# A change to a kernel

A Trainium2 kernel in raw Bass. Each change is traced through the code before it is run; then its result is given, and at the end why.

## The inputs

From the reference program:

~~~python
D_MODEL = 1024
BATCH = 1
SEQ = 1024
DEPTH = 2
DEC_BATCH = 8
DEC_SEQ = 1
PAST_LEN = 2048
PAGE_SIZE = 128
N_A = (DEPTH + 1) // 2
N_B = DEPTH - N_A
A_HEADS = 4
A_INNER = D_MODEL
A_HDIM = A_INNER // A_HEADS
CONV_W = 4
A_CHUNK = 128
B_GROUPS = ((128, 1), (512, 4), (2048, 16))
N_GROUPS = len(B_GROUPS)
B_HEADS = 4
B_HDIM = D_MODEL // 8
B_WIDTH = B_HEADS * B_HDIM
B_BLOCK = 128
N_MEM = 256
M_HEADS = 4
M_HDIM = D_MODEL // 8
M_WIDTH = M_HEADS * M_HDIM
ROPE_THETA = 10000.0
EPS = 1e-6
A_IN = 3 * A_INNER + 2 * M_WIDTH
B_IN = N_GROUPS * B_WIDTH + B_WIDTH + 2 * M_WIDTH
KV_B = N_GROUPS * 2 * B_WIDTH
kernel_name = 'yoco_mlstm_dilated_attn_step'
~~~

The reference program's inputs, by name, type and shape:

~~~text
x_prompt: float32 [1, 1024, 1024]
x_sample: float32 [8, 1, 1024]
mem_prompt: float32 [1, 256, 1024]
state_conv: float32 [1, 8, 3, 1024]
state_C: float32 [1, 8, 4, 256, 256]
state_n: float32 [1, 8, 4, 256]
state_m: float32 [1, 8, 4]
cache_win0: float32 [8, 128, 2, 4, 128]
cache_win1: float32 [8, 512, 2, 4, 128]
cache_win2: float32 [8, 2048, 2, 4, 128]
cache_mem_kv: float32 [2, 8, 256, 2, 4, 128]
g_pre: float32 [2, 1024]
g_post: float32 [2, 1024]
w_in_a: float32 [1, 1024, 4096]
conv_w_a: float32 [1, 4, 1024]
conv_b_a: float32 [1, 1024]
w_q_a: float32 [1, 4, 256, 256]
w_k_a: float32 [1, 4, 256, 256]
w_v_a: float32 [1, 4, 256, 256]
w_if_a: float32 [1, 3072, 8]
b_if_a: float32 [1, 8]
g_hn_a: float32 [1, 1024]
skip_a: float32 [1, 1024]
w_out_a: float32 [1, 1536, 1024]
g_kv: float32 [1024]
w_kv_b: float32 [1024, 3072]
w_in_b: float32 [1, 1024, 3072]
w_out_b: float32 [1, 1024, 1024]
w_mkv: float32 [2, 1024, 1024]
~~~

## The kernel

This version passes the check below. Parts that the changes do not touch are left out, as marked.

~~~python
import itertools
from contextlib import ExitStack
import concourse.bass as bass
from concourse import mybir
F32 = mybir.dt.float32
BF16 = mybir.dt.bfloat16
ALU = mybir.AluOpType
ACT = mybir.ActivationFunctionType
AX = mybir.AxisListType
P = 128
T = 1024
NS = 8
W = T + NS
SEG = W // 3
D = 1024
KT = D // P
H = 4
# ... lines 18 to 31 left out
        self.sem, self.n = sem, 0
    def up(self, by=1):
        self.n += by
        return self.sem
def build(nc, a, o):
    with ExitStack() as ctx:
# ... lines 38 to 40 left out
        def sig(name):
            if name not in signals:
                signals[name] = Signal(ctx.enter_context(nc.semaphore(name)))
            return signals[name]
# ... lines 45 to 47 left out
        WK = sb("WK", [P, 8 * WT])
        SLOT = 1536
        NSLOT = 3
        RING = sb("RING", [P, NSLOT * SLOT])
        TRIG = sb("TRIG", [P, 2 * W])
        CST = sb("CST", [P, C_END])
        VEC = sb("VEC", [P, KT, NROW])
        XTRA = sb("XTRA", [P, NCH * 3 * CH])
# ... lines 56 to 59 left out
        SM = sb("SM", [P, 660])
        PS = ctx.enter_context(nc.psum_tensor("PS", [P, 8, 512], F32))
# ... lines 62 to 76 left out
        def big(i, lo=0, hi=W):
            return BIG[:, i * W + lo:i * W + hi]
        def ht(i, lo=0, hi=W):
            return HT[:, i * W + lo:i * W + hi]
        def wk(i, lo=0, hi=W):
            return WK[:, i * WT + lo:i * WT + hi]
        def seg3(ap):
            return ap.rearrange("p (b n) -> p b n", b=3)
# ... lines 85 to 91 left out
        UT = SM[:, 32:120].rearrange("p (j n) -> p j n", n=11)
# ... lines 93 to 96 left out
        COEF = SM[:, 132:132 + 96].rearrange("p (i k) -> p i k", k=3)
        CQ = SM[:, 228:292].rearrange("p (v i) -> p v i", v=2)
        HSS = SM[:, 312:344]
        STATS = SM[:, 360:552].rearrange("p (c g n) -> p c g n", c=8, g=3)
        SHARE = SM[:, 552:648].rearrange("p (c g h) -> p c g h", c=8, g=3)
        jobs, items = [], []
        def job(name, reader="act"):
            jobs.append((name, reader))
        def item(name, loads, release=None, kts=KT):
            items.append(dict(name=name, loads=loads, release=release, kts=kts))
        def tile_of(w, n0, kts=KT):
            return w[:, n0:n0 + P].rearrange("(k p) n -> p k n", p=P), kts * P
        def proj(name, w, n0, reader="act", kts=KT):
            job(name, reader)
            item(name, [tile_of(w, n0, kts)], ("job", name), kts)
        w_in_a, w_in_b, w_kv = a["w_in_a"][0], a["w_in_b"][0], a["w_kv_b"]
        for ft in range(KT):
            job(f"xt{ft}")
        for l in range(2):
# ... lines 116 to 135 stand in the diff
        job("rows_u")
        job("rows_s")
        proj("o0_1", w_in_a, D + P)
# ... lines 139 to 145 stand in the diff
            PAIRS.append((x, w_in_a, first, None))
        PA = len(PAIRS)
# ... lines 148 to 151 left out
        for x, first in (("zg", 3), ("qm", 4), ("zm", 5)):
            for h in (0, 2):
                PAIRS.append((x, w_in_b, (first * H + h) * P, ROW_GPRE + 1))
        JOB = {name: g for g, (name, _) in enumerate(jobs)}
        ITEM = {it["name"]: n for n, it in enumerate(items)}
# ... lines 157 to 163 stand in the diff
        def read_count(g):
            r = jobs[g][1]
            return r, sum(1 for _, x in jobs[:g + 1] if x == r)
        def read_of(name):
# ... lines 168 to 174 stand in the diff
        slot_loaded = [sig(f"ring{s}_loaded") for s in range(NSLOT)]
        loaded_at, n_loaded = [], [0] * NSLOT
# ... lines 177 to 182 stand in the diff
                return job_done.sem, done(v)
            return sig("memkv_steps").sem, v
        def load_item(sp, name):
            n = ITEM[name]
            it = items[n]
            if n >= NSLOT:
                sp.wait_ge(*released(n - NSLOT))
            at = (n % NSLOT) * SLOT
            for src, size in it["loads"]:
                dst = RING[:, at:at + size]
                if len(src.shape) == 3:
                    dst = dst.rearrange("p (k n) -> p k n", k=src.shape[1])
                sp.dma_start(dst, src).then_inc(slot_loaded[n % NSLOT].sem, 16)
                at += size
        def ring(name):
            at = (ITEM[name] % NSLOT) * SLOT
            return RING[:, at:at + SLOT]
        def weights_of(name):
            n = ITEM[name]
            return slot_loaded[n % NSLOT].sem, loaded_at[n]
# ... lines 203 to 219 left out
        def xt0(kt, lo=0, hi=W):
# ... lines 221 to 317 left out
                        act.wait_ge(sig("memkv_steps").sem, 2 * KT)
# ... lines 319 to 322 left out
                                  memory_rows(l, nt).rearrange("p b n -> p (b n)")).then_inc(sig("memkv_saved").sem, 16)
# ... lines 324 to 352 left out
        def stage0_dve(dve):
            dve.wait_ge(sig("memkv_steps").sem, KT)
# ... lines 355 to 358 left out
            for kt in range(KT):
                nc.vector.scalar_tensor_tensor(out=ht(kt), in0=xt0(kt), scalar=vec(ROW_GPRE, kt), in1=wk(7),
# ... lines 361 to 373 stand in the diff
            def u(j):
# ... lines 375 to 389 stand in the diff
                        for kt in range(2):
                            ub = ub_of(2 * h + kt)
# ... lines 392 to 398 stand in the diff
            pe.wait_ge(*slot_free("gates"))
            pe.wait_ge(*read_of("v3_1"))
# ... lines 401 to 426 left out
            last.then_inc(job_done.up(), 1)
            pe_proj(pe, "o0_1", ht)
        def stage1_act(act):
            def evac_u(j):
                act.wait_ge(job_done.sem, done(f"u{j}"))
# ... lines 432 to 465 stand in the diff
                act.wait_ge(sig(f"xc{ub}_saved").sem, 32)
            nc.scalar.activation(SQC, tiles[:, :, :, T:W], ACT.Copy).then_inc(sig("sample_cols").up(), 1)
            def sigmoid0(e):
                act.wait_ge(job_done.sem, done(f"o0_{e}"))
                nc.scalar.activation(seg3(TRIG[:, e * W:(e + 1) * W]), slot3(f"o0_{e}"),
                                     ACT.Sigmoid).then_inc(job_read["act"].up(), 1)
# ... lines 472 to 497 left out
            nc.scalar.activation(QKVN[:, 0:512], PS[0:HP, s, :], ACT.Copy)
            nc.scalar.activation(QKVN[:, 512:768], PS[0:HP, s + 1, 0:256], ACT.Copy).then_inc(job_read["act"].up(), 1)
            act.wait_ge(sig("gate_rows_ready").sem, 2)
            nc.scalar.activation(RR[:, :, 1:3, :], RR[:, :, 1:3, :], ACT.Exp).then_inc(sig("rows_exp").up(), 1)
# ... lines 502 to 508 stand in the diff
                if j >= 4:
                    dve.wait_ge(job_done.sem, done(f"k{j // 2 - 2}_1"))
                    dve.wait_ge(sig(f"xc{ub}_saved").sem, 16)
                x = wk(4 + ub)
# ... lines 513 to 566 left out
        DD = WK[:, 6184:6440].rearrange("p (b n) -> p b n", b=2)
# ... lines 568 to 571 left out
        DEN = SM[:, 392:396].rearrange("p (b x) -> p b x", b=2)
# ... lines 573 to 576 left out
        def stage2_sp(sp):
# ... lines 578 to 581 left out
            for c in range(NCH):
                if c >= 3:
                    sp.wait_ge(sig("ct_done").sem, H * (c - 2))
                sp.dma_start(BS[:, c % 3].rearrange("p h x t -> p (h x t)"),
# ... lines 586 to 592 stand in the diff
# ... lines 593 to 600 left out
# ... lines 601 to 608 stand in the diff
# ... lines 609 to 611 left out
                nc.gpsimd.tensor_tensor(row, row, causal.unsqueeze(1).to_broadcast([P, H, CH]),
                                        ALU.add).then_inc(sig("rows_masked").up(), 1)
                if c == 2:
# ... lines 615 to 621 stand in the diff
# ... lines 622 to 630 left out
            h_sum(pool, "A", 1, T3), h_sum(pool, "A", 1, T4)
        def stage2_pe(pe):
            pe.wait_ge(*read_of("o0_1"))
# ... lines 634 to 640 stand in the diff
# ... lines 641 to 664 left out
                if 1 <= n <= NU:
# ... lines 666 to 682 left out
                    for kt in range(2):
                        last = nc.tensor.matmul(PS[:, 6 + kt, 0:257], KW[:, b, kt * P:(kt + 1) * P], VA[:, b, 0:257],
# ... lines 685 to 691 stand in the diff
# ... lines 692 to 775 left out
        def state_turn_pe(pe, h):
            pe.wait_ge(sig("ct_done").sem, NU - H + h + 1)
            for vt in range(2):
# ... lines 779 to 791 stand in the diff
# ... lines 792 to 807 left out
        def CTP(i, lo=0, hi=512):
            buf = state_buffer(i)
            return XTRA[:, 1024 * buf + lo:1024 * buf + hi] if buf < 3 else TRIG[:, lo:hi]
        def QWP(i, lo=0, hi=512):
            return CTP(i, 512 + lo, 512 + hi)
        def PRP(i):
            at = 512 * (i % 2)
            return RING[:, 2048 + at:2048 + at + 512] if i < EARLY_STATES else WK[:, 4128 + at:4128 + at + 512]
        STATES = 128 + 16 * (2 * H + 1)
# ... lines 817 to 822 stand in the diff
# ... lines 823 to 919 left out
        def pair_dve(dve, i):
# ... lines 921 to 923 left out
            if i < EARLY_STATES:
                dve.wait_ge(sig("prod_done").sem, i + 1)
                nc.vector.tensor_reduce(CQ[:, :, i:i + 1], PRP(i).rearrange(
                    "p (v k) -> p v k", v=2), AX.X, ALU.add).then_inc(sig("cq_done").up(), 1)
            dve.wait_ge(sig("c_decayed").sem, i + 1)
            for vt in range(2):
                c = CTP(i, vt * 256, (vt + 1) * 256)
# ... lines 931 to 937 stand in the diff
        KEYS_A, STEPS_A = 112, 116
        HELD = (2, 3), (8, 9), (20, 21), (3, 9)
        ZG = (4, 5), (14, 15), (4, 5), (4, 5)
# ... lines 941 to 947 left out
        def gated(u):
            return PAIRS[u // 2][0][1] in "oz"
# ... lines 950 to 953 left out
        def tiles2(t, lo=0, hi=W):
# ... lines 955 to 966 left out
# ... lines 967 to 974 stand in the diff
# ... lines 975 to 989 left out
                    sp.wait_ge(sig("memkv_saved").sem, 64)
# ... lines 991 to 1020 left out
        AVERAGED = PS[:, 3:6, 0:SEG]
# ... lines 1022 to 1050 left out
                yield from step_pe(pe, MEM_A, s)
# ... lines 1052 to 1062 stand in the diff
                act.wait_ge(sig("y_ready").sem, 2)
            if kind == "Ao3":
                act.wait_ge(sig("squares_summed").sem, 2)
                act.wait_ge(job_done.sem, done("var0"))
# ... lines 1067 to 1088 left out
        def gate_act(act, u):
            complete(act, u)
            z = tiles2(dest(u), ranges(u)[0], ranges(u)[2])
            nc.scalar.activation(z, z, ACT.Sigmoid if PAIRS[u // 2][0][1] == "o" else ACT.Silu)\
                .then_inc(sig("tables_applied").up(), 1)
        def layer_a_act(act):
            for h in range(2):
# ... lines 1096 to 1102 stand in the diff
                if x == 3:
# ... lines 1104 to 1111 stand in the diff
                        squares_act(act, h)
# ... lines 1113 to 1130 left out
            act.dma_start(OUT["A"].post, a["g_post"][0].partition_broadcast(P)).then_inc(sig("late_weights_loaded").sem, 16)
# ... lines 1132 to 1145 left out
        def head_dve(dve, x, h):
# ... lines 1147 to 1186 left out
            if n in (0, 2):
# ... lines 1188 to 1190 left out
                ins = nc.vector.tensor_tensor(big(6 * h + n), big(6 * h + n), big(ZG[h][n]), ALU.mult)
                if n == 1:
                    ins.then_inc(sig("y_ready").up(), 1)
# ... lines 1194 to 1205 stand in the diff
                    step_dve(dve, MEM_A, s)
# ... lines 1207 to 1217 left out
        def samples(name, nt, base, key, value, query, tiles, queries, prods, misc, free, new=None, bank=None,
                    scale=SCALE, by_tile=False):
# ... lines 1220 to 1239 left out
            return (len(SMP[name]["tiles"]) + (n - 2 * NS) // 4) if whole_group(name, n) else n % len(SMP[name]["tiles"])
        def key_tile(name, n):
            return LATE_KEYS[:, n - 2 * NS, :] if whole_group(name, n) else SMP[name]["tiles"][key_buffer(name, n)]
# ... lines 1243 to 1295 left out
                nb = len(c["tiles"])
# ... lines 1297 to 1360 left out
            nc.vector.tensor_scalar(cols[:, 0:1], cols[:, 0:1], c["scale"], None, ALU.mult).then_inc(sig("sample_max").up(), 1)
# ... lines 1362 to 1490 left out
        def memory_samples(name, l, base, order, tiles, queries, prods, q_row, free, bank=None, misc=TRIG[:, 0:1024]):
# ... lines 1492 to 1745 left out
        def block_products(pe, x, i, kts, after=lambda kt: None):
# ... lines 1747 to 2032 left out
            out_pe(pe, "A", free0, free1, (sig("out_weights_loaded").sem, 80), (sig("late_weights_loaded").sem, 128))
# ... lines 2034 to 2045 left out
        OUTR = WK[:, 7168:8208].rearrange("p (b n) -> p b n", b=2)
        ROWSTAT = WK[:, 8208:8240].rearrange("p (b n) -> p b n", b=4)
        KN = [PROB[:, x, :] for x in range(2)]
        VN = BIG[:, 8 * W:8 * W + 4096].rearrange("p (i n) -> p i n", i=8)
# ... lines 2050 to 2065 left out
        DEST_A = {"Azg0": ZG[0], "Azg1": ZG[1], "Azg2": ZG[2], "Azg3": ZG[3], "Ao1": HELD[1], "Ao2": HELD[2], "Ao3": HELD[3],
                  "Aqm01": (2, 8), "Aqm23": (14, 20), "Azm01": (3, 9), "Azm23": (15, 21)}
        DEST = {"v": 12, "zg": 12, "qm": 16, "zm": 4}
# ... lines 2069 to 2078 stand in the diff
        ORDER = ((A11, B11), (S2, T2), (A12, B21), (S3, T3), (S1, T1), (A22, T4), (S4, B22))
        NPROD = len(ORDER)
# ... lines 2081 to 2098 stand in the diff
            raw = pair_raw(p)
# ... lines 2100 to 2107 left out
        def h_block(layer, gi, t, k):
            lo, mid, hi = BOUNDS[layer][gi]
# ... lines 2110 to 2132 stand in the diff
                last = nc.vector.tensor_tensor(out, x, y, ALU.subtract)
            last.then_inc(sig("h_sums").up(), 1)
# ... lines 2135 to 2147 stand in the diff
                         w[:, n0:n0 + 2 * P].rearrange("(k p) n -> p k n", p=P)).then_inc(pair_loaded(p)[0], 16)
# ... lines 2149 to 2169 left out
        def sum_pair(pool, p):
            if p < PA:
                pool.wait_ge(*pair_loaded(p))
            elif p == PA:
                pool.wait_ge(*product_done(UA - 1, NPROD - 1))
            elif p >= PA + 2:
                pool.wait_ge(*scaled_by_act("pair", p))
            raw = pair_raw(p)
            a11, a12, a21, a22 = raw[:, 0:4, 0], raw[:, 4:8, 0], raw[:, 0:4, 1], raw[:, 4:8, 1]
            s2, s3, (s4, s4_last) = sums_of(p)
            s2, s3 = quads(s2), quads(s3)
            def then(ins):
                ins.then_inc(sig("pool_steps").up(), 1)
                pool.wait_ge(sig("pool_steps").sem, sig("pool_steps").n)
            parts = [slice(0, 2), slice(2, 4)] if p < PA else [slice(0, 4)]
            for k in parts:
                nc.gpsimd.tensor_tensor(s3[:, k], a11[:, k], a21[:, k], ALU.subtract)
            for k in parts:
                last = nc.gpsimd.tensor_tensor(a21[:, k], a21[:, k], a22[:, k], ALU.add)
            then(last)
            for k in parts:
                last = nc.gpsimd.tensor_tensor(s2[:, k], a21[:, k], a11[:, k], ALU.subtract)
            then(last)
            nc.gpsimd.tensor_tensor(quads(s4), a12[:, 0:3], s2[:, 0:3], ALU.subtract)
            nc.gpsimd.tensor_tensor(s4_last, a12[:, 3], s2[:, 3], ALU.subtract).then_inc(sig("weights_summed").up(), 1)
        def sum_pair_dve(dve, p, n):
            raw = pair_raw(p)
            a11, a12, a21, a22 = raw[:, 0:4, 0], raw[:, 4:8, 0], raw[:, 0:4, 1], raw[:, 4:8, 1]
# ... lines 2198 to 2204 stand in the diff
                return
            dve.wait_ge(step.sem, step.n)
            if n == 1:
                nc.vector.tensor_tensor(a21, a21, a22, ALU.add).then_inc(step.up(), 1)
            elif n == 2:
                nc.vector.tensor_tensor(s2, a21, a11, ALU.subtract).then_inc(step.up(), 1)
            else:
                nc.vector.tensor_tensor(quads(s4), a12[:, 0:3], s2[:, 0:3], ALU.subtract)
                nc.vector.tensor_tensor(s4_last, a12[:, 3], s2[:, 3], ALU.subtract).then_inc(sig("weights_summed").up(), 1)
# ... lines 2214 to 2219 left out
        def product_done(u, j):
            return sig("projections_done").sem, NPROD * u + j + 1
# ... lines 2222 to 2226 left out
        def complete(engine, u):
            engine.wait_ge(*summed(u, C12))
            engine.wait_ge(*copied(u, 1))
# ... lines 2230 to 2239 stand in the diff
        def step_slot(a, s):
# ... lines 2241 to 2297 left out
        FREE_B = [WK[:, 3072:3584], WK[:, 3584:4096], BIG[:, 23 * W + 24:23 * W + 536], XTRA[:, 2560:3072]]
# ... lines 2299 to 2492 left out
        def product_waits(pe, u, j):
# ... lines 2494 to 2509 left out
            elif j == 4 and u > 0:
                pe.wait_ge(*summed(u - 1, C12))
            elif j == 5:
# ... lines 2513 to 2519 stand in the diff
            a_bank, b_bank, c_bank = banks(u)
            bank = (a_bank, b_bank, a_bank, b_bank, c_bank, a_bank, c_bank)[j]
            s, t = ORDER[j]
            lo, mid, _ = ranges(u)
            product_waits(pe, u, j)
            for k in range(4):
                last = nc.tensor.matmul(PS[:, bank, 0:mid - lo], weight_block(u // 2, s, k), h_block(layer_of(u), u % 2, t, k),
                                        start=(k == 0 and j not in (2, 3, 6)), stop=(k == 3), skip_group_check=True)
                if k == 3:
                    last.then_inc(sig("projections_done").up(), 1)
                next(woven, None)
# ... lines 2531 to 2537 stand in the diff
                for _ in woven_pe(pe, x):
# ... lines 2539 to 2544 left out
            out_pe(pe, "B", free0, free1, (sig("out_weights_loaded").sem, 176), (sig("late_weights_loaded").sem, 176))
# ... lines 2546 to 2556 left out
        def query_rows_d_act(act, g):
# ... lines 2558 to 2567 left out
            for x, rows in enumerate((ROWS_QK[:, P:2 * P], ROWS_V)):
                for h in range(H):
                    act.dma_start(o[f"win{g}_s"][:, 0, x, h, :], rows[h * NS:(h + 1) * NS, :])\
# ... lines 2571 to 2577 stand in the diff
            kind = kind_of(u)
            act.wait_ge(*product_done(u, j))
            if u < UA:
                if j == 0 and u % 2 == 0:
                    first_copy_act(act, u)
            elif j == 0:
                first = u - first_unit(kind)
                if turns_by_angle(u):
                    if rotated_before(u) >= 2:
                        act.wait_ge(sig("rotated").sem, rotated_before(u) - 1)
                elif kind[0] == "v":
                    g = int(kind[1])
                    if g == 0 and first == 2:
                        act.wait_ge(*rows_saved("A", 8))
                    if g > 0 and first == 0:
                        act.wait_ge(sig("rows_turned").sem, 8 * g)
                        act.wait_ge(sig("values_moved").sem, g)
                elif kind == "zm" and first == 2:
                    act.wait_ge(sig("merged_turned").sem, 8)
                elif first == 0:
                    if kind == "zg":
                        act.wait_ge(sig("rows_turned").sem, 24)
                        act.wait_ge(sig("values_moved").sem, 3)
                    elif kind == "qm":
# ... lines 2602 to 2608 stand in the diff
                     for what, at in (("pair", scaled_pair_at), ("merge", merged_at), ("value", values_at)) for k in at(x)]
            return sig("scaled_by_act").sem, order.index((kind, n)) + 1
        def merged_act(act, c):
# ... lines 2612 to 2614 left out
            for h in range(H):
                y = MERGE[c % 3][:, 0, h * P:(h + 1) * P]
                last = nc.scalar.activation(y, y, ACT.Copy, scale=SHARE[:, c, 0, h:h + 1])
            last.then_inc(sig("scaled_by_act").up(), 1)
# ... lines 2619 to 2625 stand in the diff
# ... lines 2626 to 2674 left out
            act.dma_start(OUT["B"].post, a["g_post"][1].partition_broadcast(P)).then_inc(sig("late_weights_loaded").sem, 16)
# ... lines 2676 to 2679 left out
            for kn in last_two(2):
# ... lines 2681 to 2693 stand in the diff
            elif j == 3:
# ... lines 2695 to 2701 stand in the diff
            else:
                dve.wait_ge(*summed(u, U2))
                ins = nc.vector.tensor_tensor(u2, u2, c_bank, ALU.add)
            ins.then_inc(sig("sums_by_dve").up(), 1)
# ... lines 2706 to 2764 left out
        def layer_b_dve(dve):
# ... lines 2766 to 2768 left out
            def windows_out(ps):
# ... lines 2770 to 2779 left out
                ins.then_inc(sig("sample_out_read").up(), 1)
# ... lines 2781 to 2784 left out
# ... lines 2785 to 2791 stand in the diff
# ... lines 2792 to 2831 left out
        with nc.Block() as block:
            @block.sync
            def _(sp):
# ... lines 2835 to 2848 left out
                sp.wait_ge(sig("memkv_saved").sem, 64)
                sp.wait_ge(sig("conv_saved").sem, 32 + 16 * H)
# ... lines 2851 to 2856 stand in the diff
                layer_b_pool(pool)
            @block.scalar
            def _(act):
# ... lines 2860 to 2926 left out
~~~

## The check

Each version is built for the chip and then run in the instruction-level simulator with its race detector on. The run must end, and the outputs must be finite and agree with the reference within bounds. A version can fail by a data race, a semaphore race, a deadlock, NaN or inf, wrong values, a read of memory that it has not written, or a refusal by the build. The simulator fills memory that was never written with NaN and refuses most reads of bytes that still belong to an earlier tile. The race detector takes semaphore waits and drains, with what follows from them, as order. Queue order serves between TensorE's matmuls and transposes, except in the row-tile case below; on another engine it does not order a compute instruction's write after an earlier compute instruction's read, whatever the distance. It also counts as data races, when nothing orders them, two engines on one PSUM bank and 32-partition quadrant, reads included; two matmuls from different row tiles of one tiling mode into one bank and quadrant; and two Pool instructions in which different Q7 cores both read or both write the same 16 partitions, the cores being counted from each operand's start partition. A wait on an engine's compute instruction covers its earlier compute instructions. Most reads of SBUF or PSUM bytes last written under another tensor's name are refused, padding included.

## Change 1, to the kernel above

~~~diff
--- before.py
+++ after.py
@@ -116,20 +116,17 @@
             for kt in range(KT):
                 item(f"mkv{l}_{kt}", [(a["w_mkv"][l][kt * P:(kt + 1) * P, :], D)], ("mkv", l * KT + kt + 1))
         job("norm0")
-        def qkv_jobs(h):
-            item(f"qkv{h}", [(a[w][0, h].rearrange("(k p) n -> p k n", p=P), 512) for w in ("w_q_a", "w_k_a", "w_v_a")],
-                 ("job", f"v{h}_1"))
-            for x in "qkv":
+        for j in range(2):
+            proj(f"u{j}", w_in_a, j * P)
+        QKV_ORDER = (("v", 0),), (("q", 0), ("k", 0)), (("q", 1), ("k", 1), ("v", 1)), \
+            (("q", 2), ("k", 2), ("v", 2), ("q", 3), ("k", 3), ("v", 3))
+        FLIPPED = set()
+        for burst in QKV_ORDER:
+            for x, h in burst:
                 for e in range(2):
                     job(f"{x}{h}_{e}")
-        def u_jobs(h):
-            for e in range(2):
-                proj(f"u{2 * h + e}", w_in_a, (2 * h + e) * P)
-        u_jobs(0)
-        for h in range(H):
-            if h + 1 < H:
-                u_jobs(h + 1)
-            qkv_jobs(h)
+            FLIPPED.add(f"{burst[0][0]}{burst[0][1]}_0")
+        FLIPPED.discard("v0_0")
         job("gates")
         proj("o0_0", w_in_a, D)
         job("acol")
@@ -139,7 +136,8 @@
         for h in range(H):
             job(f"mean{h}", "dve")
             job(f"var{h}")
-        PAIRS = []
+        PAIRS = [(f"Fu{h}", w_in_a, 2 * h * P, None) for h in range(1, H)]
+        PF = len(PAIRS)
         for x, first in (("Azg0", 2 * D), ("Ao1", D + 2 * P), ("Azg1", 2 * D + 2 * P), ("Ao2", D + 4 * P),
                          ("Azg2", 2 * D + 4 * P), ("Ao3", D + 6 * P), ("Aqm01", 3 * D), ("Aqm23", 3 * D + 2 * P),
                          ("Azg3", 2 * D + 6 * P), ("Azm01", 3 * D + 4 * P), ("Azm23", 3 * D + 6 * P)):
@@ -157,7 +155,8 @@
         job_done = sig("job_done")
         job_read = {"act": sig("job_read_by_act"), "dve": sig("job_read_by_dve")}
         def slot_of(name):
-            return 3 * (JOB[name] % 2)
+            g = JOB[name]
+            return 3 * ((g + sum(1 for other in FLIPPED if JOB[other] <= g)) % 2)
         def slot3(name):
             s = slot_of(name)
             return PS[:, s:s + 3, 0:SEG]
@@ -168,7 +167,7 @@
             r, n = read_count(JOB[name])
             return job_read[r].sem, n
         def slot_free(name):
-            r, n = read_count(JOB[name] - 2)
+            r, n = read_count(JOB[name] - (1 if name in FLIPPED else 2))
             return job_read[r].sem, n
         def done(name):
             return JOB[name] + 1
@@ -177,6 +176,10 @@
         for n, it in enumerate(items):
             n_loaded[n % NSLOT] += 16 * len(it["loads"])
             loaded_at.append(n_loaded[n % NSLOT])
+        FRONT = ITEM["u0"] % NSLOT
+        front_base = loaded_at[ITEM["u0"]]
+        loaded_at[ITEM["o0_1"]] += 16 * PF
+        n_loaded[FRONT] += 16 * PF
         def released(n):
             kind, v = items[n]["release"]
             if kind == "job":
@@ -361,13 +364,32 @@
                                                op0=ALU.mult, op1=ALU.mult).then_inc(sig("h_ready").up(), 1)
         def ub_of(j):
             return (j // 2 % 2) * 2 + j % 2
+        def qkv_at(h, x):
+            at = 512 * x if h == H - 1 else (4096, 2048, 2560)[x]
+            return RING[:, at:at + 512]
+        def qkv_loaded(h, x):
+            groups = ((0, 2),), ((0, 0), (0, 1)), ((1, 0), (1, 1), (1, 2)), ((2, 0), (2, 1), (2, 2)), ((3, 0), (3, 1), (3, 2))
+            n = 0
+            for group in groups:
+                n += 16 * len(group)
+                if (h, x) in group:
+                    return sig("qkv_weights_loaded").sem, n
+        def load_qkv(sp, h, xs):
+            for x in xs:
+                src = a[("w_q_a", "w_k_a", "w_v_a")[x]][0, h].rearrange("(k p) n -> p k n", p=P)
+                sp.dma_start(qkv_at(h, x).rearrange("p (k n) -> p k n", k=2), src).then_inc(qkv_loaded(h, x)[0], 16)
         def stage1_sp(sp):
-            for h in range(H):
-                if h == 0:
-                    load_item(sp, "u0"), load_item(sp, "u1")
-                if h + 1 < H:
-                    load_item(sp, f"u{2 * h + 2}"), load_item(sp, f"u{2 * h + 3}")
-                load_item(sp, f"qkv{h}")
+            load_item(sp, "u0"), load_item(sp, "u1")
+            load_qkv(sp, 0, (2,))
+            load_pair(sp, 0)
+            sp.wait_ge(*qkv_loaded(0, 2))
+            load_qkv(sp, 0, (0, 1))
+            for h in (1, 2):
+                load_pair(sp, h)
+                sp.wait_ge(job_done.sem, done("k0_1" if h == 1 else "v1_1"))
+                load_qkv(sp, h, range(3))
+            sp.wait_ge(*product_done(2 * PF - 1, NPROD - 1))
+            load_qkv(sp, 3, range(3))
             sp.dma_start(o["conv_s"][0, :, 0:2, :], a["state_conv"][0, :, 1:3, :]).then_inc(s_out.sem, 16)
         def stage1_pe(pe):
             pe.wait_ge(sig("h_ready").sem, 1)
@@ -375,15 +397,21 @@
                 pe_proj(pe, f"u{j}", ht, before=(lambda kt: pe.wait_ge(sig("h_ready").sem, kt + 1)) if j == 0 else None)
             pe.wait_ge(sig("memkv_read").sem, 3)
             u(0), u(1)
-            for h in range(H):
-                if h + 1 < H:
-                    u(2 * h + 2), u(2 * h + 3)
-                pe.wait_ge(*weights_of(f"qkv{h}"))
-                w = ring(f"qkv{h}")
-                for x in range(3):
+            for n, burst in enumerate(QKV_ORDER):
+                if n > 0:
+                    for x in range(14 * (n - 1), 14 * n):
+                        product_pe(pe, x, iter(()))
+                for kind, h in burst:
+                    x = "qkv".index(kind)
+                    pe.wait_ge(*qkv_loaded(h, x))
+                    w = qkv_at(h, x)
+                    if kind == "v" and h == 0:
+                        pe.wait_ge(*read_of("u1"))
                     for e in range(2):
-                        name = f"{'qkv'[x]}{h}_{e}"
+                        name = f"{kind}{h}_{e}"
                         pe.wait_ge(*slot_free(name))
+                        if n > 0 and kind == "q" and h == n - 1 and e == 1:
+                            complete(pe, 2 * n - 1)
                         if x < 2:
                             pe.wait_ge(sig("xc_ready").sem, 2 * h + 2)
                         s = slot_of(name)
@@ -392,7 +420,7 @@
                             for b in range(3):
                                 rhs = wk(4 + ub, b * SEG, (b + 1) * SEG) if x < 2 else \
                                     wk(ub, 3 + b * SEG, 3 + (b + 1) * SEG)
-                                c = (x * 2 + kt) * 256 + e * P
+                                c = kt * 256 + e * P
                                 last = nc.tensor.matmul(PS[:, s + b, 0:SEG], w[:, c:c + P], rhs,
                                                         start=(kt == 0), stop=(kt == 1))
                         last.then_inc(job_done.up(), 1)
@@ -432,34 +460,39 @@
                 ub = ub_of(j)
                 if j == 0:
                     act.wait_ge(job_done.sem, done("norm0"))
-                if j >= 4:
-                    act.wait_ge(job_done.sem, done(f"v{j // 2 - 2}_1"))
                 s = slot_of(f"u{j}")
                 nc.scalar.activation(UT[:, j, :], PS[:, s + 2, SEG - 11:SEG], ACT.Copy)
                 nc.scalar.activation(seg3(wk(ub, 3, 3 + W)), slot3(f"u{j}"), ACT.Copy).then_inc(job_read["act"].up(), 1)
+            def units_u(h):
+                for x in range(14 * (h - 1), 14 * h):
+                    product_copy_act(act, x)
+                complete(act, 2 * h - 1)
+                for j in (2 * h, 2 * h + 1):
+                    nc.scalar.activation(UT[:, j, :], wk(ub_of(j), 3 + W - 11, 3 + W), ACT.Copy)
             def silu(j):
                 act.wait_ge(sig("conv_done").sem, j + 1)
                 ub = ub_of(j)
                 nc.scalar.activation(wk(4 + ub), wk(4 + ub), ACT.Silu).then_inc(sig("xc_ready").up(), 1)
                 act.wait_ge(sig("xc_ready").sem, j + 1)
                 act.dma_start(xc_d[j], wk(4 + ub)).then_inc(sig(f"xc{ub}_saved").sem, 16)
+            def evac_qkv(kind, h, e):
+                x = "qkv".index(kind)
+                name = f"{kind}{h}_{e}"
+                act.wait_ge(job_done.sem, done(name))
+                nc.scalar.activation(
+                    seg3(big(h * 6 + 2 * x + e)), slot3(name), ACT.Copy, scale=1.0 / 16 if x == 1 else 1.0).then_inc(job_read["act"].up(), 1)
             evac_u(0), evac_u(1)
             act.wait_ge(sig("memkv_saved").sem, 64)
-            for h in range(H):
-                if h + 1 < H:
-                    evac_u(2 * h + 2)
-                if h + 1 < H:
-                    silu(2 * h)
-                    silu(2 * h + 1)
-                    evac_u(2 * h + 3)
-                for x in range(3):
-                    for e in range(2):
-                        name = f"{'qkv'[x]}{h}_{e}"
-                        act.wait_ge(job_done.sem, done(name))
-                        nc.scalar.activation(
-                            seg3(big(h * 6 + 2 * x + e)), slot3(name), ACT.Copy, scale=1.0 / 16 if x == 1 else 1.0).then_inc(job_read["act"].up(), 1)
-                        if h == H - 2 and x < 2 and e == 0:
-                            silu(2 * h + 2 + x)
+            silu(0)
+            for n, burst in enumerate(QKV_ORDER):
+                if n > 0:
+                    units_u(n)
+                for m, (kind, h, e) in enumerate([(kind, h, e) for kind, h in burst for e in range(2)]):
+                    evac_qkv(kind, h, e)
+                    if n == 0 and m == 0:
+                        silu(1)
+                    if n > 0 and m in (0, 2):
+                        silu(2 * n + m // 2)
             tiles = BIG[:, :].rearrange("p (h i w) -> p i h w", h=H, i=6)
             act.wait_ge(*read_of("v3_1"))
             for ub in range(4):
@@ -502,7 +535,12 @@
             sigmoid0(1)
         def stage1_dve(dve):
             for j in range(8):
-                dve.wait_ge(*read_of(f"u{j}"))
+                if j < 2:
+                    dve.wait_ge(*read_of(f"u{j}"))
+                elif j % 2 == 0:
+                    for x in range(14 * (j // 2 - 1), 14 * (j // 2)):
+                        product_sum_dve(dve, x)
+                    complete(dve, j - 1)
                 ub = ub_of(j)
                 if j == 0:
                     dve.wait_ge(s_zero.sem, 6)
@@ -586,7 +624,7 @@
                              rr_d[c].rearrange("h x t -> (h x t)").partition_broadcast(P))\
                     .then_inc(sig(f"rows{c % 3}_broadcast").sem, 16)
                 if c == 2:
-                    load_pair(sp, 0)
+                    load_pair(sp, PF)
                 if c == 3:
                     pair_scalars_sp(sp)
                 if c == 5:
@@ -601,8 +639,17 @@
             for i in range(3, EARLY_STATES):
                 pair_store(sp, i)
                 if i == EARLY_STATES - 1:
-                    load_pair(sp, 1)
+                    load_pair(sp, PF + 1)
                 pair_load(sp, i + 2)
+        def stage1_pool(pool):
+            pool.wait_ge(sig("h_ready").sem, KT)
+            pool.wait_ge(sig("memkv_steps").sem, 2 * KT)
+            pool.wait_ge(sig("memkv_saved").sem, 64)
+            for gi in range(2):
+                for t in (T1, T2, T3, T4):
+                    h_sum(pool, "F", gi, t)
+            for p in range(PF):
+                sum_pair(pool, p)
         def stage2_pool(pool):
             for c in range(NCH):
                 pool.wait_ge(sig(f"rows{c % 3}_broadcast").sem, 16 * (c // 3 + 1))
@@ -615,7 +662,7 @@
                     pool.wait_ge(job_done.sem, done("o0_1"))
                     for gi in range(2):
                         h_sum(pool, "A", gi, T1)
-                    sum_pair(pool, 0)
+                    sum_pair(pool, PF)
                 if c == 5:
                     pair_pool(pool, 0), pair_pool(pool, 1)
                 if c == 6:
@@ -634,7 +681,7 @@
             pe.wait_ge(sig("rows_exp").sem, 1)
             for c in range(NCH):
                 last = nc.tensor.transpose(PS[:, 5, c * H:(c + 1) * H], RR[:, c, 2, :], ident[0:H, 0:H])
-            last.then_inc(sig("floor_turned").up(), 1)
+            last.then_inc(sig("turned_for_act").up(), 1)
             for n in range(NU + 2):
                 if n < NU:
                     c, h = n // H, n % H
@@ -685,7 +732,7 @@
                                                 start=True, stop=True)
                     last.then_inc(sig("update_done").up(), 1)
         def stage2_act(act):
-            act.wait_ge(sig("floor_turned").sem, 1)
+            act.wait_ge(sig("turned_for_act").sem, 1)
             nc.scalar.activation(FLOOR.rearrange("p c h -> p (c h)"), PS[:, 5, 0:NU],
                                  ACT.Copy).then_inc(sig("floor_ready").up(), 1)
             for n in range(NU + 2):
@@ -779,13 +826,13 @@
                 for kt in range(2):
                     last = nc.tensor.transpose(PS[:, state_bank(h), vt * 256 + kt * P:vt * 256 + (kt + 1) * P],
                                                CT[:, h, kt, vt * P:(vt + 1) * P], ident)
-            last.then_inc(sig("c_turned").up(), 1)
+            last.then_inc(sig("turned_for_act").up(), 1)
         def stage2_end_pe(pe):
             pe.wait_ge(sig("h_copied").sem, NU)
             for h in range(2, H):
                 state_turn_pe(pe, h)
         def state_copy_act(act, h):
-            act.wait_ge(sig("c_turned").sem, h + 1)
+            act.wait_ge(sig("turned_for_act").sem, h + 2)
             nc.scalar.activation(CO[:, h, :], PS[:, state_bank(h), :], ACT.Copy).then_inc(sig("c_copied").up(), 1)
         def states_out_act(act):
             for h in range(H):
@@ -817,6 +864,7 @@
         def hq(h):
             return BIG[:, h * 6 * W:(h * 6 + 2) * W]
         def gates_sp(sp):
+            sp.wait_ge(job_done.sem, done("v3_1"))
             for name in ("o0_0", "o0_1"):
                 load_item(sp, name)
             sp.wait_ge(sig("sample_gates_ready").sem, 2)
@@ -931,7 +979,7 @@
                 last = nc.vector.scalar_tensor_tensor(out=c, in0=QWP(i, 256, 512), scalar=VS[:, vt, h, b:b + 1],
                                                       in1=c, op0=ALU.mult, op1=ALU.add)
             last.then_inc(sig("pair_done").up(), 1)
-        XA = 14 * PA
+        XF, XA, XB = 14 * PF, 14 * (PA - PF), 14 * PA
         GATE, GATED_3 = (7, 35, 63, 91), 129
         MEAN = [x + 8 for x in GATE]
         VAR = [x + 16 for x in GATE]
@@ -967,8 +1015,8 @@
         def layer_a_sp(sp):
             pair_load(sp, EARLY_STATES + 2)
             for x in range(XA):
-                p = x // 14 + 1
-                if x % 14 == 0 and p >= 2:
+                p = PF + x // 14 + 1
+                if x % 14 == 0 and p >= PF + 2:
                     load_pair(sp, p)
                 for i in states_at(x - 1):
                     pair_store(sp, i)
@@ -1052,11 +1100,14 @@
         def layer_a_pe(pe):
             for x in range(XA):
                 woven = woven_a_pe(pe, x)
-                product_pe(pe, x, woven)
+                product_pe(pe, XF + x, woven)
                 for _ in woven:
                     pass
         def first_copy_act(act, u):
             kind = PAIRS[u // 2][0]
+            if kind in ("Fu2", "Fu3"):
+                act.wait_ge(job_done.sem, done(f"v{int(kind[2]) - 2}_1"))
+                act.wait_ge(sig("conv_done").sem, 2 * int(kind[2]) - 2)
             if kind == "Ao2":
                 act.wait_ge(sig("conv_saved").sem, 32 + 16 * H)
             if kind == "Azg2":
@@ -1096,7 +1147,7 @@
                 state_copy_act(act, h)
             for x in range(XA + 2):
                 if 1 <= x <= XA:
-                    product_copy_act(act, x - 1)
+                    product_copy_act(act, XF + x - 1)
                 if x == 2:
                     for h in range(2, H):
                         state_copy_act(act, h)
@@ -1104,8 +1155,8 @@
                     states_out_act(act)
                 for i in states_at(x + 1):
                     pair_act(act, i)
-                for u in range(2 * PA):
-                    if NPROD * (u + 1) + 1 == x and gated(u):
+                for u in range(2 * PF, 2 * PA):
+                    if NPROD * (u + 1) + 1 - XF == x and gated(u):
                         gate_act(act, u)
                 for h in range(H):
                     if x == GATE[h] + 12:
@@ -1194,12 +1245,12 @@
         def layer_a_dve(dve):
             for x in range(XA + 1):
                 if x >= 1:
-                    product_sum_dve(dve, x - 1)
+                    product_sum_dve(dve, XF + x - 1)
                 for i in states_at(x):
                     pair_dve(dve, i)
-                if x // 14 + 1 < PA and x % 14 in (10, 11):
+                if PF + x // 14 + 1 < PA and x % 14 in (10, 11):
                     for n in ((0, 1), (2, 3))[x % 14 - 10]:
-                        sum_pair_dve(dve, x // 14 + 1, n)
+                        sum_pair_dve(dve, PF + x // 14 + 1, n)
                 for h in range(H):
                     head_dve(dve, x, h)
                 for s in steps_a(x):
@@ -2069,10 +2120,10 @@
         def quads_of(ap):
             return ap.rearrange("p (k n) -> p k n", k=4)
         def layer_of(u):
-            return "A" if u < UA else "B"
+            return "F" if u < 2 * PF else "A" if u < UA else "B"
         def sums_of(p):
             x = layer_of(2 * p)
-            n = (p if x == "A" else p - PA) % 2
+            n = 0 if x == "F" else (p - (PF if x == "A" else PA)) % 2
             return S2_AT[x][n], S3_AT[x][n], S4_AT[x][n]
         A11, A12, A22, S1, S2, S3, S4 = range(7)
         B11, B21, B22, T1, T2, T3, T4 = range(7)
@@ -2081,18 +2132,22 @@
         NUNIT = 2 * len(PAIRS)
         UA = 2 * PA
         SLOTS = NPROD * (NUNIT - UA)
-        BOUNDS = {"A": ((0, 258, 516), (516, 774, W)), "B": ((0, 256, 512), (512, 772, W))}
-        S3_AT = {"A": (RING[:, 4096:4608], WK[:, 6184:6696]), "B": (RING[:, 4096:4608], WK[:, 6656:7168])}
-        S2_AT = {"A": (WK[:, 7720:8232], WK[:, 6696:7208]), "B": (WK[:, 6144:6656], XTRA[:, 0:512])}
-        S4_AT = {"A": ((CST[:, 640:1024], CST[:, 1024:1152]), (WK[:, 7208:7592], WK[:, 7592:7720])),
+        BOUNDS = {"F": ((0, 258, 516), (516, 774, W)), "A": ((0, 258, 516), (516, 774, W)), "B": ((0, 256, 512), (512, 772, W))}
+        S3_AT = {"F": (XTRA[:, 0:512],), "A": (RING[:, 4096:4608], WK[:, 6184:6696]), "B": (RING[:, 4096:4608], WK[:, 6656:7168])}
+        S2_AT = {"F": (XTRA[:, 512:1024],), "A": (WK[:, 7720:8232], WK[:, 6696:7208]), "B": (WK[:, 6144:6656], XTRA[:, 0:512])}
+        S4_AT = {"F": ((XTRA[:, 1024:1408], XTRA[:, 1408:1536]),), "A": ((CST[:, 640:1024], CST[:, 1024:1152]), (WK[:, 7208:7592], WK[:, 7592:7720])),
                  "B": ((CST[:, 256:640], CST[:, 640:768]), (CST[:, 768:1152], XTRA[:, 512:640]))}
         TB = (WK[:, 0:3072].rearrange("p (t k n) -> p t k n", t=3, k=4),
               BIG[:, 20 * W:20 * W + 3120].rearrange("p (t k n) -> p t k n", t=3, k=4))
-        TT = {"A": [[quads_of(big(n)) for n in tiles] for tiles in ((10, 11, 16), (17, 22, 23))],
+        TT = {"F": [[quads_of(big(n)) for n in tiles] for tiles in ((18, 19, 20), (21, 22, 23))],
+              "A": [[quads_of(big(n)) for n in tiles] for tiles in ((10, 11, 16), (17, 22, 23))],
               "B": [[t[:, n] for n in range(3)] for t in TB]}
         HT3 = HT[:, :].rearrange("p (k w) -> p k w", k=KT)
+        def raw_buffer(p):
+            return 0 if p < PF else (p - PF) % 2
         def pair_raw(p):
-            return RING[:, 2048 * (p % 2):2048 * (p % 2 + 1)].rearrange("p (k x n) -> p k x n", k=KT, x=2)
+            at = 2048 * raw_buffer(p)
+            return RING[:, at:at + 2048].rearrange("p (k x n) -> p k x n", k=KT, x=2)
         def quads(ap):
             return ap.rearrange("p (k n) -> p k n", n=P)
         def weight_block(p, s, k):
@@ -2110,23 +2165,24 @@
             if t == B11:
                 return HT3[:, k, lo:mid]
             if t == T1:
-                return HT3[:, k, mid:hi]
+                return quads_of(big(16 + gi))[:, k, :] if layer == "F" else HT3[:, k, mid:hi]
             if t == B21:
                 return HT3[:, 4 + k, lo:mid]
             if t == B22:
                 return HT3[:, 4 + k, mid:hi]
             return TT[layer][gi][t - T2][:, k, :]
-        H_SUMS = [("A", 0, T1), ("A", 1, T1), ("A", 0, T2), ("A", 0, T3), ("A", 0, T4), ("A", 1, T2), ("A", 1, T3), ("A", 1, T4)] + \
+        H_SUMS = [("F", gi, t) for gi in range(2) for t in (T1, T2, T3, T4)] + [("A", 0, T1), ("A", 1, T1), ("A", 0, T2), ("A", 0, T3), ("A", 0, T4), ("A", 1, T2), ("A", 1, T3), ("A", 1, T4)] + \
             [("B", gi, t) for gi in range(2) for t in (T1, T2, T3, T4)]
         def h_sum(engine, layer, gi, t):
             lo, mid, hi = BOUNDS[layer][gi]
             b11, b21 = HT3[:, 0:4, lo:mid], HT3[:, 4:8, lo:mid]
-            t1, b22 = HT3[:, 0:4, mid:hi], HT3[:, 4:8, mid:hi]
+            b12, b22 = HT3[:, 0:4, mid:hi], HT3[:, 4:8, mid:hi]
+            t1 = quads_of(big(16 + gi)) if layer == "F" else b12
             t2, t3, t4 = TT[layer][gi]
             if t > T1:
                 engine.wait_ge(*h_ready(layer, gi, T1 if t == T2 else T2))
-            out, x, y = {T1: (t1, t1, b11), T2: (t2, b22, t1), T3: (t3, t2, b11), T4: (t4, t2, b21)}[t]
-            if layer == "A":
+            out, x, y = {T1: (t1, b12, b11), T2: (t2, b22, t1), T3: (t3, t2, b11), T4: (t4, t2, b21)}[t]
+            if layer != "B":
                 for k in range(4):
                     last = nc.gpsimd.tensor_tensor(out[:, k], x[:, k], y[:, k], ALU.subtract)
             else:
@@ -2135,13 +2191,19 @@
         def h_ready(layer, gi, t):
             return sig("h_sums").sem, H_SUMS.index((layer, gi, t)) + 1
         def pair_loaded(p):
-            return slot_loaded[p % 2].sem, n_loaded[p % 2] + 16 * (p // 2 + 1)
+            if p < PF:
+                return slot_loaded[FRONT].sem, front_base + 16 * (p + 1)
+            return slot_loaded[raw_buffer(p)].sem, n_loaded[raw_buffer(p)] + 16 * ((p - PF) // 2 + 1)
         def load_pair(sp, p):
-            if p >= 2:
+            if p == 0:
+                sp.wait_ge(job_done.sem, done("u0"))
+            elif p < PF:
+                sp.wait_ge(*product_done(2 * p - 1, NPROD - 1))
+            elif p < PF + 2:
+                sp.wait_ge(job_done.sem, done("o0_1"))
+            else:
                 sp.wait_ge(*product_done(2 * p - 3, NPROD - 1))
-            else:
-                sp.wait_ge(job_done.sem, done("o0_1"))
-            if p == 1:
+            if p == PF + 1:
                 sp.wait_ge(sig("cq_done").sem, EARLY_STATES)
             _, w, n0, _ = PAIRS[p]
             sp.dma_start(pair_raw(p).rearrange("p k x n -> p k (x n)"),
@@ -2198,7 +2260,7 @@
             s2, s3, (s4, s4_last) = sums_of(p)
             s2, s3 = quads(s2), quads(s3)
             if n == 0:
-                if p == 1:
+                if p == PF + 1:
                     dve.wait_ge(sig("h_turned").sem, NU)
                 dve.wait_ge(*pair_loaded(p))
                 nc.vector.tensor_tensor(s3, a11, a21, ALU.subtract).then_inc(step.up(), 1)
@@ -2230,10 +2292,14 @@
         def dest(u):
             kind = kind_of(u)
             if u < UA:
-                return DEST_A[kind]
+                return DEST_A[kind] if u >= 2 * PF else (ub_of(u - u % 2 + 2), ub_of(u - u % 2 + 3))
             t = RAW if turns_by_angle(u) else DEST[kind.rstrip("012") if kind[0] == "v" else kind] + 2 * ((u - UA) // 2 % 2)
             return t, t + 1
+        def part(u, n, lo, hi):
+            return wk(n, 3 + lo, 3 + hi) if u < 2 * PF else big(n, lo, hi)
         def banks(u):
+            if u < 2 * PF:
+                return 6 + u % 2, 7 - u % 2, 2 if u // 2 == 1 else 5
             return u % 2, 1 - u % 2, 2
         def ranges(u):
             return BOUNDS[layer_of(u)][u % 2]
@@ -2513,7 +2579,7 @@
                 pe.wait_ge(*copied(u, 1))
             elif j == 6:
                 pe.wait_ge(*summed(u, C22))
-            if u in (0, 1, UA + 1) and ORDER[j][1] >= T1:
+            if u in (0, 1, 2 * PF, 2 * PF + 1, UA + 1) and ORDER[j][1] >= T1:
                 pe.wait_ge(*h_ready(layer_of(u), u % 2, ORDER[j][1]))
         def product_pe(pe, x, woven):
             u, j = x // NPROD, x % NPROD
@@ -2531,7 +2597,7 @@
         def layer_b_pe(pe):
             for x in range(SLOTS):
                 woven = woven_pe(pe, x)
-                product_pe(pe, XA + x, woven)
+                product_pe(pe, XB + x, woven)
                 for _ in woven:
                     pass
             for x in range(SLOTS, SLOTS + 4):
@@ -2571,7 +2637,7 @@
                         .then_inc(sig("new_rows_saved").sem, 16)
         def product_copy_act(act, x):
             u, j = x // NPROD, x % NPROD
-            if x >= XA + SLOTS or j not in (0, 2):
+            if x >= XB + SLOTS or j not in (0, 2):
                 return
             lo, mid, hi = ranges(u)
             n1, n2 = dest(u)
@@ -2602,7 +2668,7 @@
                         act.wait_ge(sig("rotated").sem, 24)
                     else:
                         act.wait_ge(*count("scores_ready", unit(2, 16)))
-            nc.scalar.activation(big(n2 if j == 0 else n1, lo, mid), PS[:, banks(u)[0], 0:mid - lo],
+            nc.scalar.activation(part(u, n2 if j == 0 else n1, lo, mid), PS[:, banks(u)[0], 0:mid - lo],
                                  ACT.Copy).then_inc(sig("projections_copied").up(), 1)
         def scaled_by_act(kind, n):
             order = [(what, k) for x in range(SLOTS)
@@ -2619,7 +2685,7 @@
         def layer_b_act(act):
             for x in range(SLOTS + 4):
                 if x >= 1:
-                    product_copy_act(act, XA + x - 1)
+                    product_copy_act(act, XB + x - 1)
                 if x == 2:
                     block_norm_act(act, "A", 8)
                 if x == 4:
@@ -2681,13 +2747,13 @@
                 act.wait_ge(*kn_stored(2, kn))
         def product_sum_dve(dve, x):
             u, j = x // NPROD, x % NPROD
-            if x >= XA + SLOTS or j in (0, 2):
+            if x >= XB + SLOTS or j in (0, 2):
                 return
             lo, mid, hi = ranges(u)
             n1, n2 = dest(u)
             a_bank, b_bank, c_bank = (PS[:, n, 0:mid - lo] for n in banks(u))
             dve.wait_ge(*product_done(u, j))
-            u2, u3 = big(n1, mid, hi), big(n2, lo, mid)
+            u2, u3 = part(u, n1, mid, hi), part(u, n2, lo, mid)
             if j == 1:
                 dve.wait_ge(*copied(u, 0))
                 ins = nc.vector.tensor_tensor(u2, u3, b_bank, ALU.add)
@@ -2695,7 +2761,7 @@
                 ins = nc.vector.tensor_tensor(u3, u3, b_bank, ALU.add)
             elif j == 4:
                 dve.wait_ge(*summed(u, U3))
-                ins = nc.vector.tensor_tensor(big(n2, mid, hi), u3, c_bank, ALU.add)
+                ins = nc.vector.tensor_tensor(part(u, n2, mid, hi), u3, c_bank, ALU.add)
             elif j == 5:
                 dve.wait_ge(*summed(u, U3))
                 ins = nc.vector.tensor_tensor(u3, u3, a_bank, ALU.subtract)
@@ -2785,7 +2851,7 @@
             b_keys = iter(range(2 * NS))
             for x in range(SLOTS + 4):
                 if x >= 1:
-                    product_sum_dve(dve, XA + x - 1)
+                    product_sum_dve(dve, XB + x - 1)
                 u, j = UA + x // NPROD - 1, x % NPROD
                 if x == 2:
                     block_norm_dve(dve, "A", 8)
@@ -2851,6 +2917,7 @@
             @block.gpsimd
             def _(pool):
                 stage0_pool(pool)
+                stage1_pool(pool)
                 stage2_pool(pool)
                 layer_a_pool(pool)
                 stage5_pool(pool)
~~~

### Trace

1. Hunks in order.
 - Jobs: u2..u7 leave; bursts `QKV_ORDER` and `FLIPPED` arrive.
 - `PAIRS` gains three front pairs, `PF` = 3.
 - `slot_of`, `slot_free`: PSUM slot parity.
 - `loaded_at`, `n_loaded`: 48 more on ring slot 1.
 - `qkv_at`, `qkv_loaded`, `load_qkv`, `stage1_sp`: RING bytes and one new semaphore, `qkv_weights_loaded`.
 - `stage1_pe`, `stage1_act`, `stage1_dve`, `stage1_pool`: front products in banks 6, 7 and 5 or 2; sums in XTRA and BIG tiles 16..23.
 - `floor_turned` and `c_turned` merge into `turned_for_act`.
 - `gates_sp` waits for `v3_1`; `XF`, `XA`, `XB`, `raw_buffer`, `pair_loaded`, `load_pair`, `part` and `banks` re-index.

2. Job numbers. xt0..7 are 0..7, norm0 8, u0 9, u1 10, v0 11 and 12, q0 13 and 14, k0 15 and 16, q1..v1 17..22, burst three 23..34. `FLIPPED` is q0_0, q1_0, q2_0. First banks: v0_0 3, v0_1 0, q0_0 0, q0_1 3, k0_0 0, k0_1 3, q1_0 3, q1_1 0, v1_1 0, q2_0 0, q2_1 3. A flipped job reuses its predecessor's slot and waits on `JOB[name] - 1`. q0_1 reuses v0_0's slot and waits for v0_1's read, which the in-order count puts after v0_0's.

3. Does the third product bank collide with a slot? `banks` gives pair 0 bank 5, pair 1 bank 2, pair 2 bank 5. The first following job on those banks is q0_1 (3..5), q1_1 (0..2) and q2_1 (3..5). Each meets `complete(pe, 2 * n - 1)` at `e == 1`, and that waits for C12, the last read of the c bank. In the other direction, Act copies unit 0's first product only after it has evacuated the previous burst. Part of `product_waits` is left out, so the wait that carries this to PE at j = 4 is not visible in full.

4. RING bytes. Items: mkv 0..15, u0 is 16 (slot 1, columns 1536..2560), u1 is 17 (slot 2, 3072..4096), o0_0 is 18, o0_1 is 19. A front pair takes columns 0..2048 and overlaps u0; `load_pair` at p = 0 waits for `done("u0")`. k0 at 2048..2560 overlaps u0 too, but SP issues it after that wait. v0 at 2560..3072 and q0 at 4096..4608 meet neither u1 nor the 1024-wide mkv rows. For h = 3 the bytes 0..1536 belong to pair 2, and `product_done(2 * PF - 1, NPROD - 1)` closes that overlap.

5. Can the single sum buffer in XTRA be rewritten early? `load_pair(sp, 1)` waits for `product_done(1, 6)`, and `load_pair(sp, 2)` for `product_done(3, 6)`. Pool's `pair_loaded(p)` therefore comes after the last read of pair p-1. Slot 1's semaphore stands at 96 after u0 (five mkv loads and u0), then 112, 128, 144, with o0_1 making 160. Each of those loads starts after a PE step that consumed the one before it, so each wait has one meaning.

6. `qkv_weights_loaded` gets the same test. The targets are v0 16, q0 and k0 48, head 1 96, head 2 144, head 3 192, and every DMA adds 16.
 - v0 to q0/k0: SP itself runs `sp.wait_ge(*qkv_loaded(0, 2))` first.
 - To head 1: SP waits for `done("k0_1")`; PE issued k0_1 after its wait for 48.
 - To head 2: SP waits for `done("v1_1")`; PE issued v1_1 after its wait for 96.
 - To head 3: SP waits only for `product_done(2 * PF - 1, NPROD - 1)`, unit 5's last product.

7. Does unit 5's last product imply that head 2's three loads have landed? PE's order is burst 2 up to v1_1, then `for x in range(14 * (n - 1), 14 * n): product_pe(...)` with n = 3, x = 28..41, and only then the burst-three loop with `pe.wait_ge(*qkv_loaded(h, x))`, target 144. Products 28..41 use pair 2's raw block and XTRA sums. Pair 2's load was issued before head 2's loads and signals another semaphore. SP issues head 2's loads after v1_1 and waits for nothing of theirs. Act's `units_u(3)`, DVE's sums and Pool's `sum_pair` do not wait on `qkv_weights_loaded` either.

8. So head 3's three DMAs can be issued while head 2's are in flight, all on one semaphore. From 96, head 2 alone reaches 144, but two of head 2's and one of head 3's reach it as well, and so do partial counts. PE's wait for 144 before q2 can then be met by increments from different DMAs. The Trainium skill, on the DMA engines, says that completion is not FIFO per issuing engine and that two in-flight DMAs sharing a semaphore can satisfy a count before the earlier one has landed; it asks for one semaphore per in-flight slot. Issue order on SP's queue does not close this.

9. Could the time taken close it? Head 2's loads have the length of fourteen products, so they would probably land first. That is timing and not an order by semaphore. Values would likely be right, yet no edge exists between head 3's increments and PE's wait for 144.

10. Remaining places.
 - Pool writes BIG 16..23 for front sums; Act's evacuations of v2 and head 3 into those tiles follow PE's burst three, which is after every product read.
 - Fu2 and Fu3 overwrite `wk(ub)`: `first_copy_act` waits for v0_1 or v1_1 and for `conv_done` 2 or 4. DVE's writes follow `copied(u, 0)`, so its own conv reads are covered.
 - xc waits: burst two needs 4 and silu(2), silu(3) ran in burst one; q3 needs 8 and silu(6), silu(7) come at m = 0 and 2 of burst three. No cycle appears.
 - `turned_for_act`: only PE raises it, 1 then h + 2.
 - `raw_buffer` at p = 14 gives 1, as 11 % 2 did.

11. Weighing. The PSUM slots, RING bytes and sum buffers close by the quoted waits. The missing edge between head 2's loads and head 3's loads is independent of values and holds on every schedule as an absent order. It should be reported as a semaphore race on `qkv_weights_loaded`, at PE's wait for 144. A data race on the q2, k2 or v2 weights would be only its consequence. The forecast is a semaphore race.

Verdict before the run: it fails with a semaphore race (chance of passing: 13 in 100).

### Result

The version failed with a semaphore race.

~~~text
SemaphoreRace: SP (I-129) increments semaphore 119:qkv_weights_loaded from 144 to 160 and is not ordered after PE (I-8264)'s wait for it >= 144, which can be met by SP (I-125) (incremented it to 112), SP (I-126) (incremented it to 128), SP (I-127) (incremented it to 144) and also by SP (I-126) (incremented it to 128), SP (I-127) (incremented it to 144) and this update: on hardware the wait may pass after either.
~~~

## Trying a fix

Steps 6 to 8 found this: I-125 to I-127 are head 2's loads, I-129 is one of head 3's, raising `qkv_weights_loaded` from 144 to 160, and I-8264 is PE's wait for 144. Head 3's loads must be issued after head 2's increments have arrived.

~~~diff
--- before.py
+++ after.py
@@ -390,4 +390,5 @@
                 load_qkv(sp, h, range(3))
             sp.wait_ge(*product_done(2 * PF - 1, NPROD - 1))
+            sp.wait_ge(*qkv_loaded(2, 2))
             load_qkv(sp, 3, range(3))
             sp.dma_start(o["conv_s"][0, :, 0:2, :], a["state_conv"][0, :, 1:3, :]).then_inc(s_out.sem, 16)
~~~

SP now waits for 144 itself while only head 2's increments can be outstanding, so head 3's come after all those that PE's wait counts. This is the form already used between v0 and q0/k0. The wait needs only issued DMAs, so no cycle arises, and no total changes. Heads 1 and 2 are already held by PE's earlier waits. The risk is a later fault that the stop hid: burst three, stage 2 or the re-indexed layer products. Chance of passing: 82 in 100.

The patched version passed the check.

The run confirms that one wait for 144 in `stage1_sp` is enough for the check; the patched version was not run on a chip. It cures the fault: head 3's loads are issued only after all of head 2's increments. It gives up the overlap of head 2's loads with head 3's, which the shared cumulative count cannot allow while PE waits for 144. The printed code shows no other place on `qkv_weights_loaded` to mend.

## Why change 1 failed

An increment that a wait did not count is safe when it is ordered after that wait, or after the increments that the wait counted. The failing version gave neither order, and the message's last clause states the consequence.

Before the change, each `qkv{h}` was a ring item: `load_item` waited for `released(n - NSLOT)` before it refilled a slot. For a `qkv{h}` item that release is the job `v{h}_1`, which PE runs after its own wait for the item's weights.

A run on a chip could give wrong values. The Trainium skill's DMA page says that DMA completion is not FIFO per issuing engine, and reports stale data on trn2 when two in-flight DMAs shared a semaphore. PE could multiply with head 2 weights that have not landed.

The trace in hindsight. Steps 7 and 8 decided it: they walked PE's order from x = 28..41 to the wait for 144 and found that head 3's issue depends on nothing after that wait. Step 8's "two of head 2's and one of head 3's" is exactly the alternative set in the message.

Step 3 rested partly on the left-out part of `product_waits`; the patched version passed with the bank assignments unchanged. The first result bears step 9 out: likely timing is not accepted as order. The trace named no second fault, and the run of the patched version showed none.

To carry over. When several DMA groups share one cumulative semaphore and the consumer waits for each group's count in turn, check that each group is issued only after the previous group's increments have all arrived, or after something that follows the consumer's wait for them. Completion of work that the consumer issues before that wait gives no such order by itself.
